# A change to a kernel

A Trainium2 kernel in raw Bass for eight cores. Each change is traced through the code before it is run; then its result is given, and at the end why.

## The inputs

From the reference program:

~~~python
D_MODEL = 1024
BATCH = 1
SEQ = 1024
DEPTH = 1
MIX_WIDTH = D_MODEL
GLA_WIDTH = MIX_WIDTH // 2
GLA_HEADS = 4
GLA_DV = GLA_WIDTH // GLA_HEADS
GLA_DK = GLA_DV // 2
GLA_GATE_RANK = 16
GLA_GATE_NORMALIZER = 16.0
GLA_CHUNK = 64
SB_WIDTH = MIX_WIDTH - GLA_WIDTH
SB_HEAD_DIM = 64
SB_HEADS = SB_WIDTH // SB_HEAD_DIM
SB_BLOCK = 128
MEM_LEN = 256
MEM_HEADS = 4
MEM_HEAD_DIM = D_MODEL // MEM_HEADS
D_FF = -(-8 * D_MODEL // (3 * 256)) * 256
RMS_EPS = 1e-6
GLA_QK_W = GLA_HEADS * GLA_DK
GLA_V_W = GLA_HEADS * GLA_DV
IN_SIZES = (GLA_QK_W, GLA_QK_W, GLA_V_W, GLA_V_W, GLA_GATE_RANK, SB_WIDTH, SB_WIDTH, SB_WIDTH)
D_IN = sum(IN_SIZES)
kernel_name = "hybrid_gla_stickbreaking_memxattn_swiglu"
_drawn_inputs = setup_inputs
def setup_inputs(seed: int = 0) -> dict:
    key = jax.random.key(seed)
    ks = jax.random.split(key, 24)
    f32 = jnp.float32
    def w(k, shape, fan_in):
        return jax.random.normal(k, (DEPTH,) + shape, f32) * (fan_in ** -0.5)
    def gain(k, n):
        return 1.0 + 0.01 * jax.random.normal(k, (DEPTH, n), f32)
    return {
        "x": jax.random.normal(ks[0], (BATCH, SEQ, D_MODEL), f32),
        "mem": jax.random.normal(ks[1], (BATCH, MEM_LEN, D_MODEL), f32),
        "mix_norm_w": gain(ks[2], D_MODEL),
        "w_in": w(ks[3], (D_MODEL, D_IN), D_MODEL),
        "w_gk_up": w(ks[4], (GLA_GATE_RANK, GLA_QK_W), GLA_GATE_RANK),
        "b_gk": 0.1 * jax.random.normal(ks[5], (DEPTH, GLA_QK_W), f32),
        "gla_norm_w": gain(ks[6], GLA_DV),
        "sb_norm_w": gain(ks[7], SB_HEAD_DIM),
        "w_out": w(ks[8], (MIX_WIDTH, D_MODEL), MIX_WIDTH),
        "xattn_norm_w": gain(ks[9], D_MODEL),
        "mem_norm_w": gain(ks[10], D_MODEL),
        "w_mq": w(ks[11], (D_MODEL, D_MODEL), D_MODEL),
        "w_mkv": w(ks[12], (D_MODEL, 2 * D_MODEL), D_MODEL),
        "mq_norm_w": gain(ks[13], MEM_HEAD_DIM),
        "mk_norm_w": gain(ks[14], MEM_HEAD_DIM),
        "w_mo": w(ks[15], (D_MODEL, D_MODEL), D_MODEL),
        "ffn_norm_w": gain(ks[16], D_MODEL),
        "w_gate_up": w(ks[17], (D_MODEL, 2 * D_FF), D_MODEL),
        "w_down": w(ks[18], (D_FF, D_MODEL), D_FF),
    }
def setup_inputs(seed=0):
    import zlib
    import numpy as np
    out = dict(_drawn_inputs(seed))
    spreads = {}
    factors = {'mix_norm_w': 4.708,
     'b_gk': 3.433,
     'gla_norm_w': 8.0,
     'sb_norm_w': 8.0,
     'xattn_norm_w': 8.0,
     'mem_norm_w': 8.0,
     'mq_norm_w': 8.0,
     'mk_norm_w': 8.0,
     'ffn_norm_w': 8.0}
    for name, (base, spread) in spreads.items():
        noise = np.random.default_rng([zlib.crc32(name.encode()), seed]).standard_normal(out[name].shape)
        drawn = base * np.exp(spread * noise) if base else spread * noise
        out[name] = __import__('jax').numpy.asarray(drawn.astype(out[name].dtype))
    for name, factor in factors.items():
        out[name] = (out[name] * factor).astype(out[name].dtype)
    return out
~~~

## The kernel

This version passes the check below. Parts that the changes do not touch are left out, as marked.

~~~python
from contextlib import ExitStack
import concourse.bass as bass
from concourse import mybir
ACT = mybir.ActivationFunctionType
ALU = mybir.AluOpType
AX = mybir.AxisListType
F32 = mybir.dt.float32
F32R = mybir.dt.float32r
BF16 = mybir.dt.bfloat16
CORES = 8
P = 128
SEQ = 1024
D = 1024
KT = D // P
TT = SEQ // P
HALF = 512
# ... lines 17 to 19 left out
GH, GDK, GDV, RANK = 4, 64, 128, 16
SUB = 32
NSUB = P // SUB
GCLAMP = 38.0 * 16.0
MASKED = -1.0e30
SBH, SBD = 8, 64
UNITS = 2 * SBH
# ... lines 27 to 36 stand in the diff
    if _c >= 2:
        PANELS.append((f"dn{_c - 2}", 2))
PANELS += [(f"dn{NCH - 2}", 2), (f"dn{NCH - 1}", 2)]
def piece_table():
    first, n = {}, 0
    for name, count in PANELS:
        first[name] = n
        n += count
    return first, n
FIRST, PIECES = piece_table()
COUNT = dict(PANELS)
def piece_of(name, j):
# ... lines 49 to 65 stand in the diff
HI_AT = [36 + 4 * s for s in range(8)] + [128] + [84, 88] + [96 + 4 * s for s in range(4)]
RAW_SLOT = slots(9, [(a, r) for a, r, _ in EXT])
HI_SLOT = slots(8, [(a, h) for a, _, h in EXT])
def split_engines():
    hi, lo = [], []
    for name, count in PANELS:
        for j in range(count):
            hi.append("dve" if name == "mv0" or name in ("vs", "mq1", "mv1") and j >= 2 else "act")
            lo.append("dve")
    return hi, lo
HI_ON, LO_ON = split_engines()
# ... lines 77 to 91 stand in the diff
        GROUPS.append(("S", 1))
    if _g == 4:
        GROUPS += [("ga0", 5), ("ga1", 6)]
# ... lines 95 to 104 left out
    for name, bank in GROUPS:
        table[name] = (bank, had[bank])
        had[bank] += 1
    return table
BANK = bank_table()
# ... lines 110 to 116 stand in the diff
            n += 1
            count[p] = n
    return group, count
USED_GROUP, USED_COUNT = last_uses()
class Steps:
    def __init__(self, eng, sem):
        self.eng, self.sem, self.done = eng, sem, 0
    def mark(self, ins):
        ins.then_inc(self.sem, 1)
        self.done += 1
        return self.done
    def settle(self, upto=None):
        self.eng.wait_ge(self.sem, upto or self.done)
def build(nc, io):
    with ExitStack() as ctx:
        BASE = 16512
        def at(name, kb, shape, dt=F32):
            return nc.alloc_sbuf_tensor_at(name, shape, dt, offset=BASE + int(kb * 1024))
        def sem(name):
            return ctx.enter_context(nc.semaphore(name))
# ... lines 137 to 139 left out
        X = 68
        xhi = at("xhi", X, [P, KT, SEQ], F32R)
        xraw = at("xraw", X + 32, [P, KT, SEQ])
        xlo = at("xlo", X + 32, [P, KT, SEQ], F32R)
        XN = 132
        xn = [at(f"xn{s}", XN + 4 * s, [P, D]) for s in range(4)]
        xthi = [at(f"xthi{s}", XN + 8 + 4 * s, [P, D], F32R) for s in range(2)]
        xtlo = [at(f"xtlo{s}", XN + 4 * s, [P, D], F32R) for s in range(2)]
        ks = at("ks", XN, [P, 4, SEQ])
# ... lines 149 to 158 stand in the diff
        ylo = at("ylo", G + 8, [P, KT, 256], F32R)
        yhi = at("yhi", G + 16, [P, KT, 256], F32R)
        negm = at("negm", G + 8, [P, P])
        kx = at("kx", G + 16, [P, 2, NSUB, P])
# ... lines 163 to 165 left out
        mraw = at("mraw", G + 8, [P, KT, MEM])
        mlo = at("mlo", G + 8, [P, KT, MEM], F32R)
        mhi = at("mhi", G + 16, [P, KT, MEM], F32R)
# ... lines 169 to 178 stand in the diff
        qT = at("qT", V + 8, [P, KT, P])
        prob = at("prob", V + 12, [P, 4, MEM])
        qsTlo = at("qsTlo", 188, [P, 4, P], F32R)
        qsThi = at("qsThi", 195, [P, 4, P], F32R)
        qsThi_odd = at("qsThi_odd", 192, [P, 4, P], F32R)
        qsTlo_odd = at("qsTlo_odd", 197, [P, 4, P], F32R)
        gout = at("gout", 190, [P, 512])
# ... lines 186 to 192 stand in the diff
        probt = at("probt", XN, [P, 8, P])
        hT = {"b": [at(f"hTb_{n}", XN + 4 + 4 * i, [P, KT, P], F32R) for i, n in enumerate(("hi", "lo"))],
              "a": [at(f"hTa_{n}", X + 44 + 4 * i, [P, KT, P], F32R) for i, n in enumerate(("hi", "lo"))]}
# ... lines 196 to 208 left out
        C = 204.125
        ident = at("ident", C, [P, P])
        ones = at("ones", C + 0.5, [P, P])
# ... lines 212 to 214 left out
        wcols = at("wcols", C + 2, [P, WC_N])
        small = at("small", C + 2.1875, [P, 192])
        ssq, lnv, rstd, rstd8 = small[:, 0:10], small[:, 10:20], small[:, 20:30], small[:, 30:31]
# ... lines 218 to 225 left out
        def bank(name):
            return ps_all[:, BANK[name][0], :]
        bank_full = [sem(f"bank_full{b}") for b in range(8)]
        bank_free = [sem(f"bank_free{b}") for b in range(8)]
        raw_landed = [sem(f"raw_landed{s}") for s in range(len(RAW_AT))]
        hi_made = {e: sem(f"hi_made_{e}") for e in ("act", "dve")}
        lo_made = {e: sem(f"lo_made_{e}") for e in ("dve",)}
# ... lines 233 to 246 stand in the diff
        mem_hi, mem_lo, kcomb_ready, kr_ready, kn_ready = (sem(n) for n in ("mem_hi", "mem_lo", "kcomb_ready", "kr_ready", "kn_ready"))
        sb_brk, sb_att, sb_av = sem("sb_brk"), sem("sb_att"), sem("sb_av")
        o_sq, o_ss, o_r = (sem(n) for n in ("o_sq", "o_ss", "o_r"))
        hT_hi, hT_lo = sem("hT_hi"), sem("hT_lo")
        x2_sq, x2_ss, r2_ready = sem("x2_sq"), sem("x2_ss"), sem("r2_ready")
        q_sq, rq_arg, rq_ln, rq_ready, nb_ready, p_ready = (sem(n) for n in ("q_sq", "rq_arg", "rq_ln", "rq_ready", "nb_ready", "p_ready"))
        x3_sq, x3_ss, r3_ready = sem("x3_sq"), sem("x3_ss"), sem("r3_ready")
        f_gate, f_hi, out_ready = sem("f_gate"), sem("f_hi"), sem("out_ready")
        act_step, dve_step, pool_step = sem("act_step"), sem("dve_step"), sem("pool_step")
        def wait_full(eng, name):
            b, n = BANK[name]
            eng.wait_ge(bank_full[b], n + 1)
        def wait_evacuated(eng, name):
            b, n = BANK[name]
            eng.wait_ge(bank_free[b], n + 1)
        def wait_bank(eng, name):
            b, n = BANK[name]
            if n:
                eng.wait_ge(bank_free[b], n)
        def full(name):
            return bank_full[BANK[name][0]]
        def freed(name):
            return bank_free[BANK[name][0]]
# ... lines 270 to 294 left out
        def _(sp):
            def piece(p):
                s, before = RAW_SLOT[p]
# ... lines 298 to 300 left out
            def pieces(a, b):
                for p in range(a, b):
                    piece(p)
            def tile(n, src):
                if n >= 4:
                    sp.wait_ge(xn_squared, n - 3)
                sp.dma_start(xn[n % 4][:], src).then_inc(xn_landed[n % 4], 16)
            def earlier_tile(t):
                if t < 2:
                    sp.wait_ge(xn_squared, TT + 1 + t)
                else:
                    sp.wait_ge(xn_used, t - 1)
                sp.dma_start(xn[t % 2][:], io["x_n"][t + 1]).then_inc(xn_landed[t % 2], 16)
# ... lines 314 to 330 stand in the diff
            for t in range(2):
                earlier_tile(t)
            pieces(FIRST["ks"], FIRST["ks"] + 4)
# ... lines 334 to 336 left out
            wait_full(sp, "go1")
            sp.dma_start(mraw[:], io["mem_t"]).then_inc(mem_landed, 16)
# ... lines 339 to 371 left out
        def _(pe):
# ... lines 373 to 383 left out
            def token_group(name, group, dst, s_hi, s_lo, per=2, wait_k=None, last_use=True, ks_=range(KT)):
                for k in ks_:
                    p, m_hi, m_lo = panel_k(name, k, per)
                    if k == 0:
                        wait_bank(pe, group)
                    if k % per == 0:
                        split_ready(p)
                    if wait_k is not None:
                        wait_k(k)
                    ins = three(dst, s_hi(k), s_lo(k), m_hi, m_lo, k == 0, k == KT - 1)
                    if k == KT - 1:
                        ins.then_inc(full(group), 1)
                    elif last_use and k % per == per - 1:
                        ins.then_inc(w_used, 1)
            def transposes(group, srcs, wait=True):
                if wait:
                    wait_bank(pe, group)
                for j, src in enumerate(srcs):
                    n = src.shape[0]
                    ins = pe.transpose(bank(group)[0:src.shape[1], j * P:j * P + n], src, ident[0:n, 0:n])
                ins.then_inc(full(group), 1)
# ... lines 405 to 471 stand in the diff
                for k in ks_:
                    p, s_hi, s_lo = panel_k("ks", k, 2)
                    if k == 0:
                        wait_bank(pe, f"ks{g}")
                    if g == 0 and k % 2 == 0:
                        split_ready(p)
                    c, fc = slice(hf * HALF, (hf + 1) * HALF), slice(f * P, (f + 1) * P)
# ... lines 479 to 481 left out
                    if k == KT - 1:
                        ins.then_inc(full(f"ks{g}"), 1)
            for t in range(TT - 1):
                if t in (2, 4):
                    key_group(0, range(0, 5) if t == 2 else range(5, KT))
                if t in (4, 6):
                    key_group(1, range(0, 3) if t == 4 else range(3, KT))
                pe.wait_ge(xt_hi, t + 1)
                pe.wait_ge(xt_lo, t + 1)
                wait_evacuated(pe, f"kT{t // 2}")
                for k in range(KT):
                    y, kc = f"y{k // 2}", slice(k * P, (k + 1) * P)
                    if t == 0:
                        wait_bank(pe, y)
                    ins = three(bank(y)[:, (k % 2) * 256:(k % 2 + 1) * 256], xthi[t % 2][:, kc], xtlo[t % 2][:, kc], ktokhi[:, t, :],
                                ktoklo[:, t, :], t == 0 and k % 2 == 0, t == TT - 2)
                    if t == TT - 2 and k % 2:
                        ins.then_inc(full(y), 1)
# ... lines 500 to 503 left out
            for k in range(KT):
# ... lines 505 to 508 left out
                for pr in range(2):
                    c, fc = slice(pr * 256, (pr + 1) * 256), slice(pr * P, (pr + 1) * P)
# ... lines 511 to 515 left out
            def gla_scores(a, b):
                for n in range(a, b):
                    r, pr, sub = n // (2 * NSUB), n // NSUB % 2, n % NSUB
# ... lines 519 to 550 left out
            def scores(u):
                h, hf = u // 2, u % 2
                r, pr = h % 2, h // 2
# ... lines 554 to 668 left out
            def down(c):
                pe.wait_ge(f_hi, c + 1)
                wait_evacuated(pe, f"hT{c}")
                last = c == NCH - 1
# ... lines 673 to 697 left out
        def _(act):
            st = Steps(act, act_step)
            def high(name, first=0, count=None):
                for j in range(first, COUNT[name] if count is None else first + count):
                    p = piece_of(name, j)
                    if HI_ON[p] == "act":
                        landed(act, p)
                        may_write_hi(act, p)
                        act.activation(w_hi_of(p)[:], raw[RAW_SLOT[p][0]][:], ACT.Identity).then_inc(hi_made["act"], 1)
            def squares(a, b):
                for t in range(a, b):
                    act.wait_ge(xn_landed[t % 4], 16 * (t // 4 + 1))
                    act.activation(xn[t % 4][:], xn[t % 4][:], ACT.Square, accum_out=ssq[:, t:t + 1]).then_inc(xn_squared, 1)
            def inverse_root(dst, ln, src, scale, ready):
                st.mark(act.activation(ln, src, ACT.Ln, bias=EPS, scale=scale))
                st.settle()
                act.activation(dst, ln, ACT.Exp, scale=-0.5).then_inc(ready, 1)
            act.preload_act_table_set("natural_log_exp_and_others")
            act.wait_ge(wcols_landed, 16)
            for k in range(KT):
# ... lines 718 to 794 stand in the diff
            for t in range(2, TT - 1):
                earlier_high(t)
            for b in range(4):
                wait_evacuated(act, f"y{b}")
                act.activation(yhi[:, 2 * b:2 * b + 2, :], yraw[:, 2 * b:2 * b + 2, :], ACT.Identity).then_inc(y_hi, 1)
            act.wait_ge(gx_ready, 1)
            act.activation(kx[:], kx[:], ACT.Exp, scale=1.0 / 16)
            act.activation(qx[:], qx[:], ACT.Exp, scale=1.0 / 16).then_inc(ge_ready, 1)
# ... lines 803 to 841 left out
            def turned_high(which, n):
                buf, g, c = "a" if which in ("mix", "ov") else "b", turned_group(which, n), slice(4 * n, 4 * n + 4)
                if buf == "a":
                    wait_full(act, g)
                    col = (WC_GLA, WC_SB)[n]
                    scale = wcols[:, col:col + 1] if which == "mix" else 1.0
# ... lines 848 to 917 left out
            for n in range(2):
                act.wait_ge(nb_ready, n + 1)
                for h in range(2 * n, 2 * n + 2):
                    ins = act.activation(prob[:, h, :], bank(f"sc{n}")[:, (h % 2) * MEM:(h % 2 + 1) * MEM], ACT.Exp, bias=nb[:, h:h + 1],
                                         scale=rq[:, h:h + 1], accum_out=den[:, h:h + 1])
# ... lines 923 to 953 left out
            def gate(c):
# ... lines 955 to 974 left out
        def _(dve):
            st = Steps(dve, dve_step)
            def low(name, first=0, count=None):
                for j in range(first, COUNT[name] if count is None else first + count):
                    p = piece_of(name, j)
                    if HI_ON[p] == "dve":
                        landed(dve, p)
                        may_write_hi(dve, p)
                        dve.tensor_copy(w_hi_of(p)[:], raw[RAW_SLOT[p][0]][:]).then_inc(hi_made["dve"], 1)
                    if LO_ON[p] == "dve":
                        dve.wait_ge(hi_made[HI_ON[p]], HI_COUNT[p])
                        dve.tensor_tensor(w_lo_of(p)[:], raw[RAW_SLOT[p][0]][:], w_hi_of(p)[:].bitcast(F32),
# ... lines 987 to 1050 stand in the diff
            for t in range(2, TT - 1):
                earlier_low(t)
            def key_tile(g):
                f, c = g // 2, slice((g % 2) * HALF, (g % 2 + 1) * HALF)
                wait_full(dve, f"ks{g}")
                dve.tensor_tensor(ks[:, f, c], bank(f"ks{g}"), rb[:, c], ALU.mult).then_inc(freed(f"ks{g}"), 1)
# ... lines 1057 to 1083 left out
            st.mark(dve.tensor_tensor(qx[:, 1], csum[:, :, P:P + 1].to_broadcast([P, 2, P]), cex, ALU.subtract))
            st.mark(dve.memset(qx[:, 2], 0.0))
            st.settle()
# ... lines 1087 to 1093 stand in the diff
            low("mk0", 0, 2)
            for r in range(2):
                wait_full(dve, f"ga{r}")
                dve.tensor_tensor(at_sb[:, r], bank(f"ga{r}")[:, 0:2 * P].rearrange("p (a i) -> p a i", a=2),
                                  gmask[:].unsqueeze(1).to_broadcast([P, 2, P]), ALU.mult).then_inc(freed(f"ga{r}"), 1)
# ... lines 1099 to 1101 left out
            for h in (0, 2, 1, 3):
                g = gout[:, h * GDV:(h + 1) * GDV]
                ins = dve.scalar_tensor_tensor(out=g, in0=bank(f"go{h % 2}")[:, h // 2 * GDV:(h // 2 + 1) * GDV], scalar=grs[:, h:h + 1],
# ... lines 1105 to 1136 left out
            for u in range(UNITS + 3):
                if u < UNITS:
# ... lines 1139 to 1141 left out
                    before = run[:, a:a + 1] if u % 2 else 1.0
                    scanned[u] = st.mark(dve.tensor_tensor_scan(out=run[:, a + 1:a + HALF + 1], data0=brk[u % 2][:], data1=brk[u % 2][:],
                                                                initial=before, op0=ALU.mult, op1=ALU.bypass))
# ... lines 1145 to 1163 left out
            def turned_low(which, n):
# ... lines 1165 to 1168 left out
                if buf == "a":
# ... lines 1170 to 1172 left out
                    if which == "mix":
                        col = (WC_GLA, WC_SB)[n]
                        ins = dve.scalar_tensor_tensor(out=dst, in0=src, scalar=wcols[:, col:col + 1], in1=high_part, op0=ALU.mult,
                                                       op1=ALU.subtract)
                    else:
                        ins = dve.tensor_tensor(dst, src, high_part, ALU.subtract)
# ... lines 1179 to 1279 left out
def lay_out(inputs):
# ... lines 1281 to 1301 left out
    order = sorted((piece_of(name, j), name, j) for name, count in PANELS for j in range(count))
    weights = np.stack([made[name][j] for _, name, j in order])
    kg = np.concatenate([w_in[:, COL_KG:COL_KG + 256], w_in[:, COL_GK:COL_GK + RANK]], axis=1)
    w_kg = np.ascontiguousarray(kg.reshape(KT, P, 272).transpose(1, 0, 2))
    up = rows(inputs["w_gk_up"])
    gains = [rows(inputs[n]).reshape(-1, P) for n in ("mix_norm_w", "xattn_norm_w", "mem_norm_w", "ffn_norm_w", "gla_norm_w")]
    sb = rows(inputs["sb_norm_w"])
    gains.append(np.concatenate([sb, sb]).reshape(1, P))
    gains += [rows(inputs[n]).reshape(-1, P) for n in ("mq_norm_w", "mk_norm_w", "b_gk")]
# ... lines 1311 to 1317 stand in the diff
    back = rows(inputs["x"])[::-1]
    maps = []
# ... lines 1320 to 1325 left out
def kernel(**inputs):
# ... lines 1327 to 1331 left out
    io = {name: nc.dram_tensor(name, a.shape, F32, kind="ExternalInput").ap() for name, a in maps[0].items()}
    io["out"] = nc.dram_tensor("out", (P, D), F32, kind="ExternalOutput").ap()
# ... lines 1334 to 1337 left out
~~~

## The check

Each version is built for the chip and then run in the instruction-level simulator with its race detector on. The run must end, and the outputs must be finite and agree with the reference within bounds. A version can fail by a data race, a semaphore race, a deadlock, NaN or inf, wrong values, a read of memory that it has not written, or a refusal by the build. The simulator fills memory that was never written with NaN and refuses most reads of bytes that still belong to an earlier tile.

## Change 1, to the kernel above

~~~diff
--- before.py
+++ after.py
@@ -27,10 +27,11 @@
 CHUNK = 256
 NCH = DFF // CHUNK
 PRIOR = SEQ - P
+KG = 256 + RANK
 WARM_UP = 10
 COL_QG, COL_KG, COL_VG, COL_GG, COL_GK, COL_QS, COL_KS, COL_VS = 0, 256, 512, 1024, 1536, 1552, 2064, 2576
 WC_MIX, WC_XA, WC_MEM, WC_FFN, WC_GLA, WC_SB, WC_MQ, WC_MK, WC_BGK, WC_N = 0, 8, 16, 24, 32, 33, 34, 36, 38, 40
-PANELS = [("gg", 4), ("qs", 4), ("qg", 2), ("vs", 4), ("vg", 4), ("ks", 4), ("mk0", 4), ("mk1", 4), ("mv0", 4),
+PANELS = [("vs", 4), ("gg", 4), ("qs", 4), ("qg", 2), ("vg", 4), ("ks", 4), ("mk0", 4), ("mk1", 4), ("mv0", 4),
           ("wo0", 4), ("wo1", 4), ("mq0", 4), ("mq1", 4), ("mv1", 4), ("mo0", 4), ("mo1", 4)]
 for _c in range(NCH):
     PANELS.append((f"gu{_c}", 4))
@@ -49,17 +50,19 @@
     if name in ("gu0", "gu1"):
         return FIRST["gu0"] + j // 2 * 4 + (name == "gu1") * 2 + j % 2
     return FIRST[name] + j
+def released(p):
+    return (FIRST["vg"] - 1, 1, p) if p < FIRST["vs"] + 4 else (p, 0, p)
 def slots(n, extensions):
-    free = [(-1, s) for s in range(n)]
+    free = [((-1, 0, -1), s) for s in range(n)]
     for after, more in extensions:
-        free += [(after, n + m) for m in range(more)]
+        free += [(released(after), n + m) for m in range(more)]
         n += more
     out = []
     for p in range(PIECES):
         before, s = min(free)
         free.remove((before, s))
-        out.append((s, before))
-        free.append((p, s))
+        out.append((s, before[2]))
+        free.append((released(p), s))
     return out
 EXT = [(FIRST["ks"] + 3, 2, 1), (FIRST["wo0"], 4, 2), (FIRST["mo0"], 6, 4)]
 RAW_AT = [0 + 4 * s for s in range(9)] + [120, 124] + [68 + 4 * s for s in range(4)] + [148 + 4 * s for s in range(6)]
@@ -77,15 +80,11 @@
 HI_COUNT = [HI_ON[:p + 1].count(HI_ON[p]) for p in range(PIECES)]
 LO_COUNT = [LO_ON[:p + 1].count(LO_ON[p]) for p in range(PIECES)]
 OUT_PARTS = [(0, 0, HALF), (1, HALF, HALF + CHUNK), (1, HALF + CHUNK, 2 * HALF)]
-GROUPS = [("kg00", 0), ("kg01", 1), ("kg10", 2), ("kg11", 3), ("gk0", 4), ("gk1", 5), ("gg", 6), ("rb0", 7), ("rb1", 4),
-          ("qs", 5), ("gate00", 0), ("gate01", 1), ("gate10", 2), ("gate11", 3), ("qg", 6)]
-for _t in range(TT):
-    if _t == 1:
-        GROUPS += [("qsT", 4), ("qgT", 5)]
-    if _t == TT - 2:
-        GROUPS += [(f"kT{b}", b) for b in range(4)]
-    GROUPS.append((f"vs{_t}", 7 - _t % 2))
-GROUPS += [("vg", 0), ("y0", 4), ("y1", 5), ("y2", 7), ("y3", 6)]
+GROUPS = [(f"kg{_t}", (7, 6, 0, 1, 2, 3, 4, 5)[_t]) for _t in range(TT)]
+GROUPS += [("vs0", 7), ("vs1", 6), ("lrT0", 4), ("lrT1", 5), ("rb0", 2), ("rb1", 3),
+           ("gate00", 0), ("gate01", 1), ("gate10", 4), ("gate11", 5), ("vs2", 7), ("vs3", 6), ("gg", 2), ("vs4", 7),
+           ("kT0", 0), ("kT1", 1), ("kT2", 3), ("kT3", 4), ("vs5", 6), ("qs", 5), ("vs6", 7), ("qg", 2), ("vs7", 6),
+           ("qsT", 5), ("qgT", 2), ("vg", 0), ("y0", 4), ("y1", 5), ("y2", 7), ("y3", 6)]
 for _g in range(8):
     GROUPS.append((f"ks{_g}", (2, 3, 0, 4, 2, 3, 0, 1)[_g]))
     if _g == 2:
@@ -110,7 +109,9 @@
 def last_uses():
     ends = {"vs": f"vs{TT - 1}", "vg": "S", "ks": "ks7", "mk0": "mem1", "mk1": "mem3", "mv0": "mem5", "mv1": "mem7"}
     group, count, n = {}, {}, 0
-    for p, name, j in sorted((piece_of(name, j), name, j) for name, pieces in PANELS for j in range(pieces)):
+    order = sorted((piece_of(name, j), name, j) for name, pieces in PANELS for j in range(pieces))
+    order.sort(key=lambda piece: released(piece[0]))
+    for p, name, j in order:
         if j == COUNT[name] - 1 and name[:2] != "dn":
             group[p] = ends.get(name, name)
         else:
@@ -149,10 +150,13 @@
         kslo = at("kslo", XN, [P, 4, SEQ], F32R)
         kshi = at("kshi", X + 28, [P, 4, SEQ], F32R)
         G = 148
-        kg = at("kg", G, [P, 2, SEQ])
+        kgt = at("kgt", G, [P, TT, 256])
         pre = at("pre", G + 8, [P, 2, SEQ])
         gt = at("gt", G + 16, [P, 2, SEQ])
-        lrt = at("lrt", G + 16, [2 * RANK, SEQ])
+        lr = at("lr", G + 16, [P, TT, RANK])
+        lrs = at("lrs", G + 16.5, [P, TT, RANK])
+        lr3 = at("lr3", G + 17, [P, TT, 3 * RANK], F32R)
+        lrt = at("lrt", G + 20, [3 * RANK, SEQ], F32R)
         ktokhi = at("ktokhi", G + 8, [P, TT - 1, 256], F32R)
         ktoklo = at("ktoklo", G + 16, [P, TT - 1, 256], F32R)
         yraw = at("yraw", G + 8, [P, KT, 256])
@@ -169,10 +173,9 @@
         kraw = at("kraw", G, [P, 2, D])
         V = 172
         vs = at("vs", V, [P, TT, 512])
-        kgraw = at("kgraw", V, [P, KT, 272])
-        kglo = at("kglo", V, [P, KT, 272], F32R)
-        kghi = at("kghi", V + 8.5, [P, KT, 256], F32R)
-        gkhl = at("gkhl", V + 16.5, [P, KT, 32], F32R)
+        kgraw = at("kgraw", V, [P, KT, KG])
+        kglo = at("kglo", V, [P, KT, KG], F32R)
+        kghi = at("kghi", V + 8.5, [P, KT, KG], F32R)
         diag = at("diag", V + 17.5, [P, TT, P])
         xres = at("xres", V, [P, D])
         q_sb = at("q_sb", V + 4, [P, D])
@@ -186,7 +189,9 @@
         vgo = at("vgo", 192, [P, 512])
         qgT = at("qgT", 194, [P, 2, P])
         qtok = at("qtok", 195, [P, 768])
-        wgu2 = at("wgu2", 195, [2 * RANK, 256])
+        kgT = at("kgT", 197, [P, 2, P])
+        wgu = at("wgu", 195, [3 * RANK, 256])
+        wgu_split = at("wgu_split", 196, [3 * RANK, 256], F32R)
         state = at("state", 198, [P, 2, P])
         csum = at("csum", 199, [P, 2, P + 1])
         rb = at("rb", 200.125, [P, SEQ])
@@ -233,14 +238,15 @@
         w_used = sem("w_used")
         wcols_landed, wgu_landed, mem_landed = sem("wcols_landed"), sem("wgu_landed"), sem("mem_landed")
         xres_landed, out_landed = sem("xres_landed"), sem("out_landed")
-        kgw_landed = [sem(f"kgw_landed{j}") for j in range(4)]
+        kgw_landed = [sem(f"kgw_landed{k}") for k in range(KT)]
         x_landed = [sem(f"x_landed{k}") for k in range(KT + 1)]
         xn_landed = [sem(f"xn_landed{s}") for s in range(4)]
         xn_squared, xn_used = sem("xn_squared"), sem("xn_used")
         ones_ready = sem("ones_ready")
         consts_ready, kgw_hi, kgw_lo, x_hi, x_lo = (sem(n) for n in ("consts_ready", "kgw_hi", "kgw_lo", "x_hi", "x_lo"))
         rstd_ready, diag_ready, log_ready, sums_ready = (sem(n) for n in ("rstd_ready", "diag_ready", "log_ready", "sums_ready"))
-        lrt_ready, decay_ready, kdec_ready = sem("lrt_ready"), sem("decay_ready"), sem("kdec_ready")
+        lr3_ready, wgu_hi, wgu_lo, decay_ready, own_keys = (sem(n) for n in ("lr3_ready", "wgu_hi", "wgu_lo", "decay_ready", "own_keys"))
+        kt_made = sem("kt_made")
         kt_hi, xt_hi, xt_lo, y_hi, y_lo = (sem(n) for n in ("kt_hi", "xt_hi", "xt_lo", "y_hi", "y_lo"))
         qs_hi, qs_apart, ks_hi, ks_lo = (sem(n) for n in ("qs_hi", "qs_apart", "ks_hi", "ks_lo"))
         gx_ready, ge_ready, gm_ready, gr_ready = (sem(n) for n in ("gx_ready", "ge_ready", "gm_ready", "gr_ready"))
@@ -314,17 +320,15 @@
             for k in range(KT):
                 for n, c in enumerate(column_parts(k)):
                     sp.dma_start(xraw[:, k, c], io["x_t"][k][:, c]).then_inc(x_landed[k + KT * n], 16)
-                    if k == 0 and n == 0:
-                        sp.dma_start(wcols[:], io["wcols"]).then_inc(wcols_landed, 16)
-                    if k % 2 == 0 and n == 0:
-                        sp.dma_start(kgraw[:, k:k + 2, :], io["w_kg"][:, k:k + 2, :]).then_inc(kgw_landed[k // 2], 16)
-            sp.dma_start(wgu2[:], io["w_gk_up2"]).then_inc(wgu_landed, 16)
-            for t in range(4):
+                    if n == 0:
+                        if k == 0:
+                            sp.dma_start(wcols[:], io["wcols"]).then_inc(wcols_landed, 16)
+                        sp.dma_start(kgraw[:, k, :], io["w_kg"][:, k, :]).then_inc(kgw_landed[k], 16)
+            sp.dma_start(wgu[:], io["w_gk_up3"]).then_inc(wgu_landed, 16)
+            pieces(FIRST["vs"], FIRST["vs"] + 4)
+            for t in range(TT):
                 tile(t, io["x_n"][t])
-            pieces(0, 4)
-            for t in range(4, TT):
-                tile(t, io["x_n"][t])
-            pieces(4, 13)
+            pieces(FIRST["gg"], 13)
             for t in range(2):
                 tile(TT + t, io["mem_n"][t])
             pieces(13, FIRST["ks"])
@@ -405,67 +409,78 @@
             pe.wait_ge(ones_ready, 1)
             for _ in range(WARM_UP):
                 pe.matmul(bank("rb0")[:, 0:P], ones[:], ones[:], start=True, stop=True)
-            def key_products(k, keys, m, first, last):
-                for hf in range(2):
+            def key_products(k, tokens, keys, first, last):
+                for t in range(TT):
                     if first:
-                        pe.wait_ge(x_hi, hf + 1)
-                    for f in range(2):
-                        c, fc, g = slice(hf * HALF, (hf + 1) * HALF), slice(f * P, (f + 1) * P), f"kg{f}{hf}"
-                        ins = pe.matmul(bank(g), keys[:, k, fc], m[:, k, c], start=first, stop=last, skip_group_check=True)
-                        if last:
-                            ins.then_inc(full(g), 1)
-            def gate_products(k, m, first, last):
-                for hf in range(2):
-                    c, g = slice(hf * HALF, (hf + 1) * HALF), f"gk{hf}"
-                    ins = pe.matmul(bank(g)[0:2 * RANK, :], gkhl[:, k, :], m[:, k, c], start=first, stop=last, skip_group_check=True)
+                        pe.wait_ge(x_hi, 1 + t // 4)
+                    ins = pe.matmul(bank(f"kg{t}")[:, 0:KG], tokens[:, k, t * P:(t + 1) * P], keys[:, k, :], start=first, stop=last,
+                                    skip_group_check=True)
                     if last:
-                        ins.then_inc(full(g), 1)
+                        ins.then_inc(full(f"kg{t}"), 1)
             for k in range(KT):
-                pe.wait_ge(kgw_hi, k // 2 + 1)
+                pe.wait_ge(kgw_hi, k + 1)
                 if k:
                     pe.wait_ge(x_hi, k + 2)
-                key_products(k, kghi, xhi, k == 0, False)
-                pe.wait_ge(kgw_lo, k // 2 + 1)
-                key_products(k, kglo, xhi, False, False)
-                gate_products(k, xhi, k == 0, False)
+                key_products(k, xhi, kghi, k == 0, False)
+                pe.wait_ge(kgw_lo, k + 1)
+                key_products(k, xhi, kglo, False, False)
                 pe.wait_ge(x_lo, k + 1)
-                key_products(k, kghi, xlo, False, k == KT - 1)
-                gate_products(k, xlo, False, k == KT - 1)
+                key_products(k, xlo, kghi, False, k == KT - 1)
             def own(name, group, per=2, width=512, ks_=range(KT), last_use=True):
                 token_group(name, group, bank(group)[:, 0:width], lambda k: xhi[:, k, 0:P], lambda k: xlo[:, k, 0:P], per, ks_=ks_,
                             last_use=last_use)
+            def value_products(t):
+                tk = slice(t * P, (t + 1) * P)
+                token_group("vs", f"vs{t}", bank(f"vs{t}"), lambda k: xhi[:, k, tk], lambda k: xlo[:, k, tk], last_use=t == TT - 1)
+            def ranks_turned():
+                pe.wait_ge(consts_ready, 1)
+                pe.wait_ge(lr3_ready, 1)
+                for hf in range(2):
+                    wait_bank(pe, f"lrT{hf}")
+                    for t in range(4):
+                        ins = pe.transpose(bank(f"lrT{hf}")[0:3 * RANK, t * P:(t + 1) * P], lr3[:, 4 * hf + t, :].bitcast(F32), ident[:])
+                    ins.then_inc(full(f"lrT{hf}"), 1)
+            def rstd_rows():
+                pe.wait_ge(diag_ready, 1)
+                for hf in range(2):
+                    wait_bank(pe, f"rb{hf}")
+                    for t in range(4):
+                        ins = pe.matmul(bank(f"rb{hf}")[:, t * P:(t + 1) * P], ones[:], diag[:, 4 * hf + t, :], start=True, stop=True)
+                    ins.then_inc(full(f"rb{hf}"), 1)
+            def gates():
+                pe.wait_ge(wgu_hi, 1)
+                pe.wait_ge(wgu_lo, 1)
+                for f in range(2):
+                    for hf in range(2):
+                        g = f"gate{f}{hf}"
+                        wait_evacuated(pe, f"lrT{hf}")
+                        wait_bank(pe, g)
+                        pe.matmul(bank(g), wgu_split[:, f * P:(f + 1) * P], lrt[:, hf * HALF:(hf + 1) * HALF], start=True,
+                                  stop=True).then_inc(full(g), 1)
+            def decays_turned():
+                pe.wait_ge(decay_ready, 1)
+                for b in range(4):
+                    transposes(f"kT{b}", [gt[:, pr, t * P:(t + 1) * P] for t in range(2 * b, min(2 * b + 2, TT - 1)) for pr in range(2)])
+            value_products(0)
+            value_products(1)
+            ranks_turned()
+            rstd_rows()
+            gates()
+            value_products(2)
+            value_products(3)
             own("gg", "gg")
-            pe.wait_ge(consts_ready, 1)
-            pe.wait_ge(diag_ready, 1)
-            for hf in range(2):
-                wait_bank(pe, f"rb{hf}")
-                for t in range(4):
-                    ins = pe.matmul(bank(f"rb{hf}")[:, t * P:(t + 1) * P], ones[:], diag[:, 4 * hf + t, :], start=True, stop=True)
-                ins.then_inc(full(f"rb{hf}"), 1)
+            value_products(4)
+            decays_turned()
+            value_products(5)
             own("qs", "qs")
-            pe.wait_ge(wgu_landed, 16)
-            for f in range(2):
-                for hf in range(2):
-                    g = f"gate{f}{hf}"
-                    pe.wait_ge(lrt_ready, hf + 1)
-                    wait_bank(pe, g)
-                    pe.matmul(bank(g), wgu2[:, f * P:(f + 1) * P], lrt[:, hf * HALF:(hf + 1) * HALF], start=True,
-                              stop=True).then_inc(full(g), 1)
+            value_products(6)
             own("qg", "qg", 4, 256)
-            def decayed_keys(b):
-                transposes(f"kT{b}", [gt[:, pr, t * P:(t + 1) * P] for t in range(2 * b, min(2 * b + 2, TT - 1)) for pr in range(2)])
-            for t in range(TT):
-                tk = slice(t * P, (t + 1) * P)
-                if t == 1:
-                    wait_evacuated(pe, "qs")
-                    transposes("qsT", [qtok[:, j * P:(j + 1) * P] for j in range(4)])
-                    wait_evacuated(pe, "qg")
-                    transposes("qgT", [qtok[:, 512 + j * P:512 + (j + 1) * P] for j in range(2)])
-                if t == TT - 2:
-                    pe.wait_ge(kdec_ready, 1)
-                    for b in range(4):
-                        decayed_keys(b)
-                token_group("vs", f"vs{t}", bank(f"vs{t}"), lambda k: xhi[:, k, tk], lambda k: xlo[:, k, tk], last_use=t == TT - 1)
+            value_products(7)
+            wait_evacuated(pe, "qs")
+            transposes("qsT", [qtok[:, j * P:(j + 1) * P] for j in range(4)])
+            wait_evacuated(pe, "qg")
+            pe.wait_ge(own_keys, 1)
+            transposes("qgT", [qtok[:, 512 + j * P:512 + (j + 1) * P] for j in range(2)] + [kgt[:, 0, j * P:(j + 1) * P] for j in range(2)])
             own("vg", "vg", last_use=False)
             def key_group(g, ks_=range(KT)):
                 f, hf = g // 2, g % 2
@@ -718,77 +733,81 @@
                 for n, c in enumerate(column_parts(k)):
                     act.wait_ge(x_landed[k + KT * n], 16)
                     act.activation(xhi[:, k, c], xraw[:, k, c], ACT.Identity, scale=wcols[:, WC_MIX + k:WC_MIX + k + 1]).then_inc(x_hi, 1)
-                    if k % 2 == 0 and n == 0:
-                        act.wait_ge(kgw_landed[k // 2], 16)
-                        act.activation(kghi[:, k:k + 2, :], kgraw[:, k:k + 2, 0:256], ACT.Identity)
-                        act.activation(gkhl[:, k:k + 2, 0:RANK], kgraw[:, k:k + 2, 256:272], ACT.Identity).then_inc(kgw_hi, 1)
+                    if n == 0:
+                        act.wait_ge(kgw_landed[k], 16)
+                        act.activation(kghi[:, k, :], kgraw[:, k, :], ACT.Identity).then_inc(kgw_hi, 1)
+            act.wait_ge(wgu_landed, 16)
+            act.activation(wgu_split[:], wgu[:], ACT.Identity).then_inc(wgu_hi, 1)
+            high("vs")
             squares(0, 4)
-            high("gg")
+            for t in range(1, TT, 2):
+                wait_full(act, f"kg{t}")
+                act.activation(lr[:, t, :], bank(f"kg{t}")[:, 256:KG], ACT.Copy)
+                act.activation(kgt[:, t, :], bank(f"kg{t}")[:, 0:256], ACT.Copy).then_inc(freed(f"kg{t}"), 1)
             squares(4, TT)
             act.wait_ge(xn_squared, TT)
             inverse_root(rstd[:, 0:TT], lnv[:, 0:TT], ssq[:, 0:TT], 1.0 / D, rstd_ready)
+            def value_tile(t):
+                wait_full(act, f"vs{t}")
+                act.activation(vs[:, t, :], bank(f"vs{t}"), ACT.Identity, scale=rstd[:, t:t + 1]).then_inc(freed(f"vs{t}"), 1)
+            act.wait_ge(rstd_ready, 1)
+            value_tile(0)
             for hf in range(2):
-                wait_full(act, f"gk{hf}")
-                act.activation(lrt[:, hf * HALF:(hf + 1) * HALF], bank(f"gk{hf}")[0:2 * RANK, :], ACT.Copy).then_inc(freed(f"gk{hf}"), 1)
-            high("qs")
+                wait_full(act, f"lrT{hf}")
+                act.activation(lrt[:, hf * HALF:(hf + 1) * HALF], bank(f"lrT{hf}")[0:3 * RANK, :], ACT.Copy).then_inc(freed(f"lrT{hf}"), 1)
+            value_tile(1)
             for hf in range(2):
                 wait_full(act, f"rb{hf}")
                 act.activation(rb[:, hf * HALF:(hf + 1) * HALF], bank(f"rb{hf}"), ACT.Copy).then_inc(freed(f"rb{hf}"), 1)
-            wait_full(act, "gg")
-            act.activation(gout[:], bank("gg"), ACT.Silu, scale=rstd[:, 0:1]).then_inc(freed("gg"), 1)
-            high("qg")
-            act.preload_act_table_set("natural_log_exp_and_others")
-            high("vs", 0, 2)
             for f in range(2):
                 for hf in range(2):
                     g = f"gate{f}{hf}"
                     wait_full(act, g)
                     act.activation(pre[:, f, hf * HALF:(hf + 1) * HALF], bank(g), ACT.Identity,
                                    bias=wcols[:, WC_BGK + f:WC_BGK + f + 1]).then_inc(freed(g), 1)
-            high("vs", 2)
-            wait_full(act, "qs")
-            act.wait_ge(diag_ready, 1)
-            act.activation(qtok[:, 0:512], bank("qs"), ACT.Identity, scale=rstd8).then_inc(freed("qs"), 1)
-            wait_full(act, "qg")
-            act.activation(qtok[:, 512:768], bank("qg")[:, 0:256], ACT.Identity, scale=rstd8).then_inc(freed("qg"), 1)
+            high("gg", 0, 2)
             for f in range(2):
                 for hf in range(2):
                     wait_evacuated(act, f"gate{f}{hf}")
             st.mark(act.activation(gt[:], pre[:], ACT.Abs))
             st.settle()
             st.mark(act.activation(gt[:], gt[:], ACT.Exp, scale=-1.0))
+            high("gg", 2)
             st.settle()
             act.activation(gt[:], gt[:], ACT.Ln, bias=1.0).then_inc(log_ready, 1)
-            def value_tile(t):
-                wait_full(act, f"vs{t}")
-                act.activation(vs[:, t, :], bank(f"vs{t}"), ACT.Identity, scale=rstd[:, t:t + 1]).then_inc(freed(f"vs{t}"), 1)
-            value_tile(0)
-            wait_full(act, "qsT")
-            act.activation(qsThi[:].rearrange("p j t -> p (j t)"), bank("qsT"), ACT.Identity).then_inc(qs_hi, 1)
-            high("vg", 0, 2)
-            value_tile(1)
+            value_tile(2)
+            value_tile(3)
+            high("qs", 0, 2)
             act.wait_ge(sums_ready, 1)
             act.activation(gt[:, :, 0:PRIOR], gt[:, :, 0:PRIOR], ACT.Exp, scale=1.0 / 16).then_inc(decay_ready, 1)
-            high("vg", 2)
+            high("qs", 2)
+            value_tile(4)
+            for t in range(TT - 1):
+                act.wait_ge(kt_made, t + 1)
+                act.activation(ktokhi[:, t, :], kgt[:, t + 1, :], ACT.Identity).then_inc(kt_hi, 1)
+            wait_full(act, "gg")
+            act.activation(gout[:], bank("gg"), ACT.Silu, scale=rstd[:, 0:1]).then_inc(freed("gg"), 1)
+            act.preload_act_table_set("natural_log_exp_and_others")
+            value_tile(5)
+            high("qg")
+            wait_full(act, "qs")
+            act.wait_ge(diag_ready, 1)
+            act.activation(qtok[:, 0:512], bank("qs"), ACT.Identity, scale=rstd8).then_inc(freed("qs"), 1)
+            value_tile(6)
+            wait_full(act, "qg")
+            act.activation(qtok[:, 512:768], bank("qg")[:, 0:256], ACT.Identity, scale=rstd8).then_inc(freed("qg"), 1)
+            squares(TT, TT + 2)
+            act.wait_ge(xn_squared, TT + 2)
+            inverse_root(rstd[:, TT:TT + 2], lnv[:, TT:TT + 2], ssq[:, TT:TT + 2], 1.0 / D, rstd_ready)
             def earlier_high(t):
                 act.wait_ge(xn_landed[t % 2], 16 * (4 + t // 2))
                 act.activation(xthi[t % 2][:], xn[t % 2][:], ACT.Identity).then_inc(xt_hi, 1)
-            value_tile(2)
-            value_tile(3)
-            squares(TT, TT + 2)
-            act.wait_ge(xn_squared, TT + 2)
-            inverse_root(rstd[:, TT:TT + 2], lnv[:, TT:TT + 2], ssq[:, TT:TT + 2], 1.0 / D, rstd_ready)
-            value_tile(4)
-            value_tile(5)
-            for t in range(TT - 1):
-                if t % 2 == 0:
-                    wait_full(act, f"kT{t // 2}")
-                act.activation(ktokhi[:, t, :], bank(f"kT{t // 2}")[:, (t % 2) * 256:(t % 2 + 1) * 256], ACT.Identity,
-                               scale=rstd[:, t + 1:t + 2]).then_inc(kt_hi, 1)
+            high("vg")
+            value_tile(7)
+            wait_full(act, "qsT")
+            act.activation(qsThi[:].rearrange("p j t -> p (j t)"), bank("qsT"), ACT.Identity).then_inc(qs_hi, 1)
             earlier_high(0)
             earlier_high(1)
-            value_tile(6)
-            value_tile(7)
             high("ks")
             wait_full(act, "vg")
             act.activation(vgo[:], bank("vg"), ACT.Identity, scale=rstd[:, 0:1]).then_inc(freed("vg"), 1)
@@ -987,64 +1006,75 @@
                                           ALU.subtract).then_inc(lo_made["dve"], 1)
             dve.wait_ge(wcols_landed, 16)
             for k in range(KT):
-                if k % 2 == 0:
-                    dve.wait_ge(kgw_hi, k // 2 + 1)
-                    dve.tensor_tensor(kglo[:, k:k + 2, 0:256], kgraw[:, k:k + 2, 0:256], kghi[:, k:k + 2, :].bitcast(F32), ALU.subtract)
-                    dve.tensor_tensor(gkhl[:, k:k + 2, RANK:2 * RANK], kgraw[:, k:k + 2, 256:272], gkhl[:, k:k + 2, 0:RANK].bitcast(F32),
-                                      ALU.subtract).then_inc(kgw_lo, 1)
+                dve.wait_ge(kgw_hi, k + 1)
+                dve.tensor_tensor(kglo[:, k, :], kgraw[:, k, :], kghi[:, k, :].bitcast(F32), ALU.subtract).then_inc(kgw_lo, 1)
                 dve.wait_ge(x_hi, k + 2)
                 dve.scalar_tensor_tensor(out=xlo[:, k, :], in0=xraw[:, k, :], scalar=wcols[:, WC_MIX + k:WC_MIX + k + 1],
                                          in1=xhi[:, k, :].bitcast(F32), op0=ALU.mult, op1=ALU.subtract).then_inc(x_lo, 1)
-            low("gg")
+            dve.wait_ge(wgu_hi, 1)
+            lo_rows = slice(2 * RANK, 3 * RANK)
+            dve.tensor_tensor(wgu_split[lo_rows], wgu[lo_rows], wgu_split[lo_rows].bitcast(F32), ALU.subtract).then_inc(wgu_lo, 1)
+            low("vs")
+            for t in range(0, TT, 2):
+                wait_full(dve, f"kg{t}")
+                dve.tensor_copy(lr[:, t, :], bank(f"kg{t}")[:, 256:KG])
+                dve.tensor_copy(kgt[:, t, :], bank(f"kg{t}")[:, 0:256]).then_inc(freed(f"kg{t}"), 1)
+            dve.wait_ge(rstd_ready, 1)
+            for t in range(TT):
+                wait_evacuated(dve, f"kg{t}")
+            scaled = st.mark(dve.tensor_tensor(lrs[:], lr[:], rstd[:, 0:TT].unsqueeze(2).to_broadcast([P, TT, RANK]), ALU.mult))
+            st.settle(scaled)
+            st.mark(dve.tensor_copy(lr3[:, :, 2 * RANK:3 * RANK], lrs[:]))
+            high_part = st.mark(dve.tensor_copy(lr3[:, :, 0:RANK], lrs[:]))
+            st.settle(high_part)
+            dve.tensor_tensor(lr3[:, :, RANK:2 * RANK], lrs[:], lr3[:, :, 0:RANK].bitcast(F32), ALU.subtract).then_inc(lr3_ready, 1)
             dve.wait_ge(consts_ready, 1)
-            dve.wait_ge(rstd_ready, 1)
             for t in range(TT):
                 dve.tensor_scalar(diag[:, t, :], ident[:], rstd[:, t:t + 1], None, ALU.mult)
             dve.tensor_scalar(rstd8, rstd[:, 0:1], GDK ** -0.5, None, ALU.mult).then_inc(diag_ready, 1)
-            low("qs")
-            for hf in range(2):
-                c = slice(hf * HALF, (hf + 1) * HALF)
-                wait_evacuated(dve, f"rb{hf}")
-                wait_evacuated(dve, f"gk{hf}")
-                dve.tensor_tensor(lrt[:, c], lrt[:, c], rb[0:2 * RANK, c], ALU.mult).then_inc(lrt_ready, 1)
-            for f in range(2):
-                for hf in range(2):
-                    c, g = slice(hf * HALF, (hf + 1) * HALF), f"kg{f}{hf}"
-                    wait_full(dve, g)
-                    dve.tensor_tensor(kg[:, f, c], bank(g), rb[:, c], ALU.mult).then_inc(freed(g), 1)
-            low("qg")
-            low("vs")
+            dve.tensor_scalar(kgt[:, 0, :], kgt[:, 0, :], rstd[:, 0:1], None, ALU.mult).then_inc(own_keys, 1)
+            low("gg")
             dve.wait_ge(log_ready, 1)
             st.mark(dve.scalar_tensor_tensor(out=pre[:], in0=pre[:], scalar=0.0, in1=gt[:], op0=ALU.min, op1=ALU.subtract))
             st.mark(dve.memset(csum[:, :, 0:1], 0.0))
             st.settle()
             st.mark(dve.memset(gt[:, :, 0:1], 0.0))
             for f in range(2):
-                dve.tensor_tensor_scan(out=csum[:, f, 1:P + 1], data0=pre[:, f, 0:P], data1=pre[:, f, 0:P], initial=0.0,
-                                       op0=ALU.add, op1=ALU.bypass)
-            for f in range(2):
                 ins = dve.tensor_tensor_scan(out=gt[:, f, 1:PRIOR], data0=pre[:, f, P:SEQ - 1], data1=pre[:, f, P:SEQ - 1],
                                              initial=0.0, op0=ALU.add, op1=ALU.bypass)
             ins.then_inc(sums_ready, 1)
+            for f in range(2):
+                st.mark(dve.tensor_tensor_scan(out=csum[:, f, 1:P + 1], data0=pre[:, f, 0:P], data1=pre[:, f, 0:P], initial=0.0,
+                                               op0=ALU.add, op1=ALU.bypass))
+            low("qs")
+            def decayed(t):
+                g, tile = f"kT{t // 2}", kgt[:, t + 1, :]
+                wait_full(dve, g)
+                dve.scalar_tensor_tensor(out=tile, in0=tile, scalar=rstd[:, t + 1:t + 2], in1=bank(g)[:, (t % 2) * 256:(t % 2 + 1) * 256],
+                                         op0=ALU.mult, op1=ALU.mult).then_inc(kt_made, 1)
+            def decayed_low(t):
+                wait_full(dve, "kT3")
+                dve.wait_ge(kt_hi, t + 1)
+                ins = dve.tensor_tensor(ktoklo[:, t, :], kgt[:, t + 1, :], ktokhi[:, t, :].bitcast(F32), ALU.subtract)
+                if t % 2 or t == TT - 2:
+                    ins.then_inc(freed(f"kT{t // 2}"), 1)
+            for t in range(TT - 1):
+                decayed(t)
+                if t:
+                    decayed_low(t - 1)
+            decayed_low(TT - 2)
+            low("qg")
+            low("vg", 0, 2)
             dve.wait_ge(qs_hi, 1)
             dve.tensor_tensor(qsTlo[:].rearrange("p j t -> p (j t)"), bank("qsT"), qsThi[:].rearrange("p j t -> p (j t)").bitcast(F32),
                               ALU.subtract).then_inc(freed("qsT"), 1)
             wait_full(dve, "qgT")
-            dve.tensor_copy(qgT[:].rearrange("p j t -> p (j t)"), bank("qgT")[:, 0:256]).then_inc(freed("qgT"), 1)
-            low("vg")
-            dve.wait_ge(decay_ready, 1)
-            dve.tensor_tensor(gt[:, :, 0:PRIOR], gt[:, :, 0:PRIOR], kg[:, :, P:SEQ], ALU.mult).then_inc(kdec_ready, 1)
+            dve.tensor_copy(qgT[:].rearrange("p j t -> p (j t)"), bank("qgT")[:, 0:256])
+            dve.tensor_copy(kgT[:].rearrange("p j t -> p (j t)"), bank("qgT")[:, 256:512]).then_inc(freed("qgT"), 1)
+            low("vg", 2)
             def earlier_low(t):
                 dve.wait_ge(xt_hi, t + 1)
                 dve.tensor_tensor(xtlo[t % 2][:], xn[t % 2][:], xthi[t % 2][:].bitcast(F32), ALU.subtract).then_inc(xt_lo, 1)
-            wait_full(dve, "kT3")
-            for t in range(TT - 1):
-                g = f"kT{t // 2}"
-                dve.wait_ge(kt_hi, min(t // 2 * 2 + 2, TT - 1))
-                ins = dve.scalar_tensor_tensor(out=ktoklo[:, t, :], in0=bank(g)[:, (t % 2) * 256:(t % 2 + 1) * 256],
-                                               scalar=rstd[:, t + 1:t + 2], in1=ktokhi[:, t, :].bitcast(F32), op0=ALU.mult, op1=ALU.subtract)
-                if t % 2 or t == TT - 2:
-                    ins.then_inc(freed(g), 1)
             earlier_low(0)
             earlier_low(1)
             low("ks")
@@ -1087,7 +1117,7 @@
             dve.tensor_scalar(kx[:], kx[:], GCLAMP, None, ALU.min)
             dve.tensor_scalar(qx[:, 0], qx[:, 0], GCLAMP, None, ALU.min).then_inc(gx_ready, 1)
             dve.wait_ge(ge_ready, 1)
-            dve.tensor_tensor(kx[:], kx[:], kg[:, :, 0:P].unsqueeze(2).to_broadcast([P, 2, NSUB, P]), ALU.mult)
+            dve.tensor_tensor(kx[:], kx[:], kgT[:].unsqueeze(2).to_broadcast([P, 2, NSUB, P]), ALU.mult)
             dve.tensor_tensor(qx[:, 0:2], qx[:, 0:2], qgT[:].unsqueeze(1).to_broadcast([P, 2, 2, P]), ALU.mult).then_inc(gm_ready, 1)
             key_tile(3)
             key_tile(4)
@@ -1311,7 +1341,7 @@
     wcols = np.ascontiguousarray(np.concatenate(gains).T)
     mem = rows(inputs["mem"])
     shared = {
-        "weights": weights, "w_kg": w_kg, "w_gk_up2": np.ascontiguousarray(np.concatenate([up, up])), "wcols": wcols,
+        "weights": weights, "w_kg": w_kg, "w_gk_up3": np.ascontiguousarray(np.concatenate([up, up, up])), "wcols": wcols,
         "mem_n": np.ascontiguousarray(mem.reshape(2, P, D)),
         "mem_t": np.ascontiguousarray(mem.T.reshape(KT, P, MEM).transpose(1, 0, 2)),
     }
~~~

### Trace

1. Inventory, in diff order.
- `KG`=272; "vs" becomes the first panel.
- `released(p)` orders slot reuse in `slots`; the free-list keys become tuples.
- `GROUPS`: kg0..7 on banks 7,6,0,1,2,3,4,5, then vs, lrT, rb, gate, gg, kT, qs, qg, qsT, qgT.
- `last_uses` counts `w_used` in released order.
- Buffers: `kgt`, `lr`, `lrs`, `lr3`, `lrt` (48 rows), `kghi` at 272 wide, `kgT`, `wgu`, `wgu_split`.
- Semaphores: 8 `kgw_landed`, plus `lr3_ready`, `wgu_hi`, `wgu_lo`, `own_keys`, `kt_made`.
- The SP, PE, ACT and DVE streams are reordered. `kx` now multiplies by `kgT`, and the host array is `w_gk_up3`.

2. Piece numbers: vs 0-3, gg 4-7, qs 8-11, qg 12-13, vg 14-17, ks 18-21. `released(0..3)` = (13,1,p), between (13,0,13) and (14,0,14). Raw slots, nine: pieces 0-8 take slots 0-8, p9 follows p4, p10 p5, p11 p6, p12 p7, p13 p8, p14 p9, p17 p12, p18 p13, p19 vs0. High slots, eight: p8 follows p4, p11 p7, p12 p8, p13 p9, p14 p10, p17 p13, p18 vs0. Does `w_used` agree? PE order of last uses is gg (1,2,3), qs (4,5,6), qg with per=4 (7), vs7 (8,9,10). `order` sorted by `released` gives p4-6 = 1-3, p8-10 = 4-6, p12 = 7, p0-2 = 8-10. They match, and `last_use=t == TT - 1` keeps the other value tiles silent. The bodies of `piece` and `may_write_hi` are left out.

3. `HI_COUNT` needs each engine to make pieces in index order. ACT: vs, gg 0-1, gg 2-3, qs, qg, vg, ks. DVE: vs, gg, qs, qg, vg 0-1, vg 2-3, ks. Both ascend; vs2 and vs3 high parts are on DVE within `low("vs")`.

4. Banks in sequence. Bank 7: kg0, vs0, vs2, vs4, vs6, y2. Bank 6: kg1, vs1, vs3, vs5, vs7, y3. Bank 0: kg2, gate00, kT0, vg. Bank 1: kg3, gate01, kT1. Bank 2: kg4, rb0, gg, qg, qgT, ks0. Bank 3: kg5, rb1, kT2. Bank 4: kg6, lrT0, gate10, kT3, y0. Bank 5: kg7, lrT1, gate11, qs, qsT, y1. PE issues each bank's groups in this order, with `wait_bank` before each after the first. Every group frees once: even kg by DVE, odd by ACT, kT by `decayed_low` at t=1,3,5,6. The warm-up writes bank 2 before kg4; both writers are PE, whose matmuls, the Trainium skill says in its TensorE page, complete in program order, and kg4 begins with `start=True`.

5. Key products: `xhi[:, k, tile]` is [128,128] stationary and `kghi[:, k, :]` is 272 columns moving, within 512. The output is 1088 bytes in a 2048-byte bank. `1 + t // 4` waits for column part 0 for t=0..3 and both for t=4..7; k≥1 waits k+2. `kglo` overwrites `kgraw[:, k]` only after `kgw_hi` k+1, when ACT has read it.

6. Addresses in KB: `kgraw` 172-180.5, `kghi` 180.5-189, `diag` 189.5-193.5, so none collide. `vs` starts at 172 over `kglo`; `value_tile(0)` waits for vs0, which follows all key products on PE. `lr` 164-164.5, `lrs` 164.5-165, `lr3` 165-166.5, `lrt` 168-172, all under `gt` 164-172. Can ACT's Abs into `gt` overtake a reader? It has waited for all gate groups full; these follow the transposes, which follow `lr3_ready`. Ordered. `gout` 190-192 over `diag` is written after gg, which PE issues after both rb groups.

7. Ranks. Even `lr` is copied by DVE, odd by ACT, with the free on the following copy. DVE waits all eight evacuations before `lrs`, then settles `scaled`, then `high_part`. Columns are high, low, high; weight rows are high, high, low since `lo_rows` = 32:48. The product gives hh+lh+hl. The third block was issued before the instruction raising `lr3_ready`, and VectorE's queue is FIFO. The transposes give 48 by 128 outputs; `lrt` and `wgu_split` are both F32R with K=48. The start partition 32 is shared by both DVE inputs. PE waits for `wgu_hi` and `wgu_lo`.

8. Decays. After `log_ready`, `pre` is settled, scans fill `gt` 1..895, and `sums_ready` is raised. The csum scans still read `pre`; can `ktokhi` (156-163) overwrite it? ACT writes `ktokhi[:, 0]` after `kt_made` 1, raised by a DVE instruction behind the scans and `low("qs")`. Same FIFO engine, so closed. `ktoklo` (164-171) over `gt`: `decayed_low` begins with `wait_full(dve, "kT3")`, the last transpose reading `gt`.

9. Trips: t=0 scales `kgt[:, 1]` by rstd column 1 and kT0 columns 0-255. t=3 uses `kgt[:, 4]`, kT1 columns 256-511. t=6 uses `kgt[:, 7]`, kT3 columns 0-255. Source order t then pr puts feature pr*128 at the matching column. `decayed_low(t)` waits `kt_hi` t+1, which follows `kt_made` t+1, so its read of the scaled tile is ordered. The y loop's evacuation wait covers both parts.

10. Own keys: `kgt[:, 0]` is scaled after `wait_evacuated(dve, "kg0")`, raised by the copy that wrote it. PE waits `own_keys`. `kgT` at 197-198 lies over `qtok[:, 512:768]`; DVE writes it after qgT is full, when all readers of those columns are done. `qsTlo_odd` at 197-199 also covers `state`; its writer is left out. `kx` reads `kgT` after `ge_ready`, behind `gx_ready` raised later on DVE than the copy. `wgu` and `wgu_split` (195-197) under `qtok`: ACT writes `qtok` after gates full.

11. Cycle search. ACT `high("qs", 0, 2)` needs `w_used` 1 and 2 from gg. PE's gg needs rb0 freed, gg highs and lows, and value tiles 0-3 ahead of it; all of these precede the wait on ACT, and DVE makes the gg lows before `log_ready`. DVE `low("qs")` needs ACT's second qs part, which follows `decay_ready`; `sums_ready` was raised first. ACT then waits `kt_made`: DVE needs kT from PE, behind vs4, whose bank was freed by `value_tile(2)`. `high("qg")` needs qs uses 4 and 5; PE's qs needs gate11 freed and qs splits, both earlier. PE's qg needs gg freed by the Silu, which precedes `high("qg")`. vg highs need at most qg full, already awaited. On SP, piece 9 waits for gg use and pieces 14-17 for qs or qg uses; tile 8 waits `xn_squared` 5. `earlier_tile(0)` waits 9, raised after pieces ACT needs have been sent. No cycle appears.

12. Removed waits: DVE no longer waits for rb before reading it in `key_tile`; `log_ready` comes later on ACT than the rb copies and closes that. Silu is followed by the preload of the log/exp set before `inverse_root`. `ktoklo`, `lrs` and `kgT` are all written before their first reads.

13. Weighing: no printed line yields a fault. The riskiest access is `ktoklo` over `gt` and `ktokhi` over `pre`, closed by `wait_full(dve, "kT3")` and `act.wait_ge(kt_made, t + 1)`. Remaining risk lies in left-out slot helpers and late aliases. The forecast is that the version passes.

Verdict before the run: it passes the check (chance of passing: 82 in 100).

### Result

The version passed the check.

## Why change 1 passed

A near version deadlocked:

~~~text
DeadlockException: Deadlock detected!
simulate(): machine quiescent with 28 timeline(s) still parked — deadlock:
  core 0 I-1208: parked on SemWait { wait: SyncWait { sync_type: semaphore, id: 108, ant_name: Some("bank_free0"), wait_mode: sem_ge_imm, wait_value: Some(3), wait_reg: None }, receive_overhead_ns: 12 }
  core 0 I-276: parked on SemWait { wait: SyncWait { sync_type: semaphore, id: 168, ant_name: Some("xn_used"), wait_mode: sem_ge_imm, wait_value: Some(1), wait_reg: None }, receive_overhead_ns: 0 }
[cut]
~~~

From that version to this one:

~~~diff
--- before.py
+++ after.py
@@ -247,5 +247,5 @@
         rstd_ready, diag_ready, log_ready, sums_ready = (sem(n) for n in ("rstd_ready", "diag_ready", "log_ready", "sums_ready"))
         lr3_ready, wgu_hi, wgu_lo, decay_ready, own_keys = (sem(n) for n in ("lr3_ready", "wgu_hi", "wgu_lo", "decay_ready", "own_keys"))
-        kt_made, kt_lo = sem("kt_made"), sem("kt_lo")
+        kt_made = sem("kt_made")
         kt_hi, xt_hi, xt_lo, y_hi, y_lo = (sem(n) for n in ("kt_hi", "xt_hi", "xt_lo", "y_hi", "y_lo"))
         qs_hi, qs_apart, ks_hi, ks_lo = (sem(n) for n in ("qs_hi", "qs_apart", "ks_hi", "ks_lo"))
@@ -504,5 +504,5 @@
                 pe.wait_ge(xt_hi, t + 1)
                 pe.wait_ge(xt_lo, t + 1)
-                pe.wait_ge(kt_lo, t + 1)
+                wait_evacuated(pe, f"kT{t // 2}")
                 for k in range(KT):
                     y, kc = f"y{k // 2}", slice(k * P, (k + 1) * P)
@@ -1057,5 +1057,6 @@
                 dve.wait_ge(kt_hi, t + 1)
                 ins = dve.tensor_tensor(ktoklo[:, t, :], kgt[:, t + 1, :], ktokhi[:, t, :].bitcast(F32), ALU.subtract)
-                ins.then_inc(kt_lo, 1)
+                if t % 2 or t == TT - 2:
+                    ins.then_inc(freed(f"kT{t // 2}"), 1)
             for t in range(TT - 1):
                 decayed(t)
~~~

The riskiest place is the bank handover after the transposed decays. Bank 0 serves `kg2`, `gate00`, `kT0` and `vg` in that order, so `wait_bank(pe, "vg")` waits for `bank_free0` to reach 3. `kg2` and `gate00` supply two increments. The third must come after DVE's last read of `kT0`, which is in `decayed(1)`. In this version it comes from the later `decayed_low(1)`, which does not read the bank itself: `ins.then_inc(freed(f"kT{t // 2}"), 1)` under `if t % 2 or t == TT - 2`, at t = 1, 3, 5 and 6, once for each of the four kT groups.

The near version put `ins.then_inc(kt_lo, 1)` on that instruction instead, and its y loop waited on `kt_lo`. The operands were ordered, but no kT bank was ever released. Its message shows this for bank 0: I-1208 is parked on `bank_free0` with value 3, the count that `wait_bank(pe, "vg")` asks for. I-276 waits for `xn_used` 1, which is `earlier_tile(2)` on SP; likely it follows because PE never reaches the later products.

The deciding rule is in the code: each entry in `GROUPS` whose bank has a later user must raise its bank's free count once, because the next user waits for the number of earlier groups. The free is also late enough: `decayed_low(t)` waits for `kt_hi` t+1, which ACT raises only after `kt_made` t+1, the completion of `decayed(t)`, so the bank's reads have finished before it.

The trace in hindsight. The forecast was right. Step 4 decided it: it listed bank 0 as kg2, gate00, kT0, vg and found that "Every group frees once", with kT freed "by `decayed_low` at t=1,3,5,6". Step 9 adds that the y loop waits on that same free. Step 2 rested on the left-out bodies of `piece` and `may_write_hi`, and step 10 left the writer of `qsTlo_odd` open. The pass settles both doubts for the simulator's check; on a chip, not run. The trace did not spell out that `vg` needs count 3, the wait on which the near version stopped.

To carry over. When a change moves the last read of a PSUM group to another instruction or gives it a new semaphore, recount the bank's free increments for every group against the next user's `wait_bank` value. A new data semaphore does not replace the bank's free.
